# A change to a kernel

A Trainium2 kernel in raw Bass. Each change is traced through the code before it is run; then its result is given, and at the end why.

## The inputs

From the reference program:

~~~python
D_MODEL = 1024
BATCH = 1
SEQ = 256
DEPTH = 2
N_GROUPS = 4
GROUP_WIDTH = D_MODEL // N_GROUPS
D_MIX = N_GROUPS * GROUP_WIDTH
HEAD_DIM = 64
CHUNK = 64
EPS = 1e-6
MASK_VALUE = -1e30
MIN_POS = 1e-30
HA = GROUP_WIDTH // HEAD_DIM
DK_A = HEAD_DIM
DV_A = HEAD_DIM
HB = GROUP_WIDTH // HEAD_DIM
DK_B = HEAD_DIM // 2
DV_B = HEAD_DIM
GLA_GATE_RANK = 16
GLA_GATE_NORMALIZER = 16.0
HC = GROUP_WIDTH // HEAD_DIM
MLA_Q_RANK = 256
MLA_KV_RANK = 128
MLA_NOPE = 64
MLA_ROPE = 32
MLA_V = HEAD_DIM
ROPE_THETA = 10000.0
Q_BLOCK = 128
HD = GROUP_WIDTH // HEAD_DIM
DK_D = HEAD_DIM
DV_D = HEAD_DIM
GDN_CONV = 4
D_FF = 2816
FFN_CONV = 3
IN_SPLITS = (
    HA * DK_A, HA * DK_A, HA * DV_A, HA * DV_A,
    HB * DK_B, HB * DK_B, HB * DV_B, GLA_GATE_RANK, HB * DV_B,
    MLA_Q_RANK, MLA_KV_RANK, MLA_ROPE,
    HD * DK_D, HD * DK_D, HD * DV_D, HD, HD, HD * DV_D,
)
D_IN = sum(IN_SPLITS)
N_HEADS_A = 4
N_HEADS_B = 4
N_HEADS_C = 4
N_HEADS_D = 4
N_KV_D = 2
IDX_HEADS = 8
def setup_inputs(seed=0):
    out = dict(first_inputs(seed))
    for name, value in second_inputs(seed + 1).items():
        if name != "x":
            out[name + "_2"] = value
    return out
def setup_inputs(seed=0):
    import zlib
    import numpy as np
    out = dict(_drawn_inputs(seed))
    spreads = {}
    factors = {'lambda_k1_2': 4.733,
     'lambda_q2_2': 3.273,
     'lambda_k2_2': 3.541,
     'diff_subln_2': 46.564,
     'sinks_2': 32.013,
     'norm_post_mix_2': 4.28,
     'norm_pre_mlp_2': 4.3,
     'norm_post_mlp_2': 14.652,
     'b_forget_2': 26.36}
    for name, (base, spread) in spreads.items():
        noise = np.random.default_rng([zlib.crc32(name.encode()), seed]).standard_normal(out[name].shape)
        drawn = base * np.exp(spread * noise) if base else spread * noise
        out[name] = jnp.asarray(drawn.astype(out[name].dtype))
    for name, factor in factors.items():
        out[name] = (out[name] * factor).astype(out[name].dtype)
    return out
~~~

## The kernel

This version passes the check below. Parts that the changes do not touch are left out, as marked.

~~~python
from contextlib import ExitStack
import numpy as np
import concourse.bass as bass
from concourse import mybir
F32 = mybir.dt.float32
ALU = mybir.AluOpType
ACT = mybir.ActivationFunctionType
AX = mybir.AxisListType
P = 128
T = 256
NT = T // P
DM = 1024
# ... lines 13 to 15 left out
HD = 64
EPS = 1e-6
NEG = -1e30
LEVELS = (1, 2, 4, 8, 16, 32, 64, 128)
CHUNK = 64
# ... lines 21 to 24 left out
class Psum:
    def __init__(self, nc, ctx, banks):
        self.t = banks
        self.full = [ctx.enter_context(nc.semaphore(f"bank{b}_filled")) for b in range(8)]
        self.free = [ctx.enter_context(nc.semaphore(f"bank{b}_freed")) for b in range(8)]
# ... lines 30 to 40 left out
class LayerBanks:
    def __init__(self, psum, layer):
        self.psum, self.layer = psum, layer
    def place(self, name):
        return self.psum.at[self.layer, name]
    def claim(self, pe, name, bank=None):
        psum = self.psum
        assert (self.layer, name) not in psum.at, name
        b = psum.following() if bank is None else bank
        psum.uses[b] += 1
        psum.at[self.layer, name] = (b, psum.uses[b])
        if psum.uses[b] > 1:
            pe.wait_ge(psum.free[b], psum.uses[b] - 1)
        return psum.t[:, b, :]
# ... lines 55 to 60 left out
    def bank(self, name):
        return self.psum.t[:, self.place(name)[0], :]
    def pair(self, name, other):
        a, b = self.place(name)[0], self.place(other)[0]
        return self.psum.t[:, a:b + 1:b - a, 0:2 * P].rearrange("p g (a c) -> p g a c", c=P)
    def full_of(self, name):
        return self.psum.full[self.place(name)[0]]
    def filled(self, name):
        b, n = self.place(name)
        return self.psum.full[b], n
    def freed(self, name):
        assert (self.layer, name) not in self.psum.given_back, name
        self.psum.given_back.add((self.layer, name))
        return self.psum.free[self.place(name)[0]], 1
# ... lines 75 to 81 left out
class Signals:
    def __init__(self, nc, ctx, per_layer, earlier=None):
        shared = [n for n in per_layer if earlier and n in earlier.sem]
        self.sem = {n: earlier.sem[n] if n in shared else ctx.enter_context(nc.semaphore(n)) for n in per_layer}
# ... lines 86 to 89 left out
    def due(self, layer, name, n):
        return self.sem[name], self.base[name] + layer * self.per_layer[name] + n
# ... lines 92 to 94 left out
class Ring:
    def __init__(self, nc, ctx, entries, slots):
        self.t = slots
        self.full = [ctx.enter_context(nc.semaphore(f"slot{s}_filled")) for s in range(SLOTS)]
        self.free = [ctx.enter_context(nc.semaphore(f"slot{s}_freed")) for s in range(SLOTS)]
        self.taken = ctx.enter_context(nc.semaphore("slots_taken"))
        self.rounded = ctx.enter_context(nc.semaphore("panels_rounded"))
        self.subtracted = ctx.enter_context(nc.semaphore("panels_subtracted"))
# ... lines 103 to 109 left out
    def load(self, sp, n):
        name, source, k, c0, c1 = self.entries[n]
        if source is not None:
# ... lines 113 to 116 left out
            for rows, columns, part in parts_of(source):
                sp.dma_start(view[:, rows, columns], part).then_inc(self.full[n % SLOTS], 16)
# ... lines 119 to 135 left out
    def freed(self, name):
        return self.ring.free[self.number(name) % SLOTS], 1
# ... lines 138 to 143 left out
class Memory:
    def __init__(self, nc, ctx, tag, parts):
        with ExitStack() as plain:
            self.plain = {n: plain.enter_context(nc.sbuf_tensor(f"{tag}_{n}", [P, w], F32)) for n, w in parts.items()}
        self.other = {f"{tag}_{n}": ctx.enter_context(nc.sbuf_tensor(f"{tag}_{n}_rounded", [P, w], mybir.dt.float32r))
# ... lines 149 to 152 left out
    def rounded(self, ap):
        return bass.AP(tensor=self.other[ap.tensor.name], offset=ap.offset, ap=ap.ap)
def as_float32(ap):
    return ap.bitcast(F32)
# ... lines 157 to 162 left out
def firsts(a, c):
    return a.rearrange("p r (s c) -> p r s c", c=2 * c)[:, :, :, 0:c]
def seconds(a, c):
    return a.rearrange("p r (s c) -> p r s c", c=2 * c)[:, :, :, c:2 * c]
def packed(a, c):
    return a.rearrange("p r (s c) -> p r s c", c=c)
def shaped(ap, *shape):
    if len(shape) == 1:
        return ap
    names = "abcd"[:len(shape)]
    sizes = {n: s for n, s in zip(names[1:], shape[1:])}
    return ap.rearrange(f"p ({' '.join(names)}) -> p {' '.join(names)}", **sizes)
# ... lines 175 to 192 left out
    for name, part in parts.items():
        assert next(part, "over") == "over", name
TAIL_PANELS = 3
class Kit:
    def __init__(self, nc, ctx, x, columns, rounded, hT, mixT, ident, eps, stat, junk):
        self.nc = nc
        self.hi_and_lo = shaped(rounded(columns(0, 2 * KT * T)), 2, KT, T)
        self.x, self.columns, self.rounded, self.hT, self.mixT = x, columns, rounded, hT, mixT
        self.ident, self.eps, self.stat, self.junk = ident, eps, stat, junk
        self.used = []
        self.sems = {n: ctx.enter_context(nc.semaphore(n)) for n in (
# ... lines 204 to 206 left out
    def statistics_of_y(self, act, psum, event, t, names):
        A_, s, junk = self.nc.scalar.activation, self.stat, self.junk
        act.wait_ge(*psum.filled(names[0]))
        A_(junk, psum.bank(names[0]), ACT.Square, accum_out=s[:, t:t + 1]).then_inc(self.sems["y_squared"], 1)
# ... lines 211 to 214 left out
        A_(junk, psum.bank(names[1]), ACT.Square, accum_out=s[:, 4 + t:5 + t]).then_inc(self.sems["y_squared"], 1)
# ... lines 216 to 218 left out
        A_(s[:, 8 + t:9 + t], s[:, 6 + t:7 + t], ACT.Exp, scale=-0.5).then_inc(self.sems["y_rstd"], 1)
    def statistics_of_x(self, act, event, t, x_halves, spare):
        A_, s = self.nc.scalar.activation, self.stat
# ... lines 222 to 228 left out
        A_(s[:, 18 + t:19 + t], s[:, 16 + t:17 + t], ACT.Exp, scale=-0.5).then_inc(self.sems["rstd"], 1)
        act.drain()
        A_(spare[:, 2 * t + 1, :], self.x[:, t, 512:DM], ACT.Copy, scale=s[:, 18 + t:19 + t]).then_inc(self.sems["upper_scaled"], 1)
# ... lines 232 to 240 left out
    def round_upper_half(self, act, t):
        self.nc.scalar.activation(self.rounded(self.mixT[:, 4:8, t * P:(t + 1) * P]), self.hT[:, 4:8, t * P:(t + 1) * P],
                                  ACT.Copy).then_inc(self.sems["upper_rounded"], 1)
# ... lines 244 to 262 left out
        out, bank = self.hT[:, 0:4, t * P:(t + 1) * P], shaped(psum.bank(f"{name}_{t}0"), 4, P)
# ... lines 264 to 273 left out
        V, rounded, tokens = self.nc.vector, self.rounded, slice(t * P, (t + 1) * P)
# ... lines 275 to 282 left out
        V, rounded, tokens = self.nc.vector, self.rounded, slice(t * P, (t + 1) * P)
# ... lines 284 to 290 left out
    def mm(self, out, lhsT, rhs, start=True, stop=True):
        ins = self.nc.tensor.matmul(out, lhsT, rhs, start=start, stop=stop)
        if self.used:
            ins.then_inc(*self.used.pop(0))
        return ins
# ... lines 296 to 303 left out
        last = self.mm(out[:, 0:T], w[1], h[:, 0, :], False, False)
# ... lines 305 to 308 left out
        for freed in self.used:
# ... lines 310 to 326 left out
    def rows_by(self, pe, psum, ring, what, lhs, panel, t, after=None):
# ... lines 328 to 340 left out
    def down(self, pe, psum, ring, lhs, n_panels, wait_product, after):
        banks = [psum.claim(pe, f"y{i}") for i in range(4)]
        end = n_panels - 1
        def part(n, tiles):
# ... lines 345 to 376 left out
def shape_constants1():
# ... lines 378 to 387 left out
    pair = np.zeros((P, 2, P), np.float32)
# ... lines 389 to 405 left out
    row, col = i[:, None] % CHUNK, i[None, :CHUNK]
# ... lines 407 to 409 left out
    level = np.zeros((P, 7, CHUNK), np.float32)
# ... lines 411 to 417 left out
    spans, pairs, chosen = np.zeros((P, 9, P), np.float32), np.zeros((P, 5, P), np.float32), np.zeros((P, 5, CHUNK), np.float32)
    for n, half in enumerate(LEVELS[:-1]):
# ... lines 420 to 422 left out
        spans[:, n] = block & np.where(t_at >= half, (s_at >= half) & (s_at <= t_at), (s_at < half) & (s_at > t_at))
        if 1 < half < CHUNK:
            pairs[:, n - 1] = (s_ // half) == (t_ // half)
            chosen[:, n - 1] = np.eye(P, dtype=np.float32)[:, np.arange(P) % (2 * half) < half]
    spans[:, 7], spans[:, 8] = i[:, None] > i[None, :], i[:, None] <= i[None, :]
    put("spans", spans)
    put("pairs", pairs)
    put("chosen", chosen)
# ... lines 431 to 433 left out
def params1(a):
# ... lines 435 to 440 left out
    def rows(v):
        v = np.asarray(v)
        return np.broadcast_to(v, (P,) + v.shape)
# ... lines 444 to 463 left out
    return out
SIGNALS1 = {
    "o_sq": 3, "code": 1, "v_T": 2, "mla_sq": 1, "mla_c": 2, "mla_cn": 1, "rot_in": 2, "qT": 1, "kT": 2, "probs": 2, "PT": 3, "mla_v": 1, "l2_sq": 1,
    "g_ready": 1, "qk_norm": 1, "level_X": 5, "lmat": 1, "level_T": 5, "tok_D": 1, "uw": 3, "qe": 1, "state_D": 4, "v_new": 4, "mix_split": 5, "gT":
# ... lines 468 to 474 stand in the diff
UT = D_FF2 // P
IDX_HEADS = 8
TOPK = 64
# ... lines 478 to 516 left out
def params2(a):
# ... lines 518 to 523 left out
    def rows(v):
        v = np.asarray(v)
        return np.broadcast_to(v, (P,) + v.shape)
# ... lines 527 to 553 left out
def panels1(A, layer):
# ... lines 555 to 559 left out
    def rows_of(half, n):
        w = wout(512 * half, 512 * half + 512)
        return w[:, 2:6, :] if n else [(slice(0, 2), ALL, w[:, 0:2, :]), (slice(2, 4), ALL, w[:, 6:8, :])]
# ... lines 563 to 570 left out
    return f"{('gate', 'up')[j % 2]}{q}" if q < FT // 2 else f"down{j - FT + 2}"
def block1(nc, ctx, kit, banks, ring_all, A):
    rounded, hT, mixT = kit.rounded, kit.hT, kit.mixT
    buf = Area(kit.columns(FIELD1, FIELD1 + N_SMALL1), N_SMALL1)
# ... lines 575 to 580 stand in the diff
        return ring_all.of(f"1{layer}")
    def due_in(layer):
        return lambda name, n: S.due(layer, name, n)
    const = buf(N_CONST1 - N_CONST0)
    gain_rows = buf(DM)
    par = buf(DEPTH, N_COLS1)
    def C(name, rows=P):
        lo, hi = CONST1[name]
        return const[0:rows, lo - N_CONST0:hi - N_CONST0]
# ... lines 590 to 598 left out
    work = Area(kit.columns(2 * KT * T, FIELD1), FIELD1 - 2 * KT * T)
# ... lines 600 to 607 left out
    Tm, Um, NTm = (work(8, CHUNK) for _ in range(3))
    cth = shaped(work.tensor[:, at:work.at], 6, T)
    Xm = work(8, CHUNK)
    at = work.at
    lstr, lincT = (work(8, CHUNK) for _ in range(2))
# ... lines 613 to 628 left out
    for m, n_rows in (("B", 1), ("A", 2)):
        if m == "A":
            for_C = work.at
        g = G[m] = Group()
        g.name, g.R = m, n_rows
        g.q, g.k, g.lf = (work(n_rows, T) for _ in range(3))
        g.vT, g.gate = work(2, T), work(2, T)
# ... lines 636 to 654 stand in the diff
    vtokC = area(NT, GW)
    assert area.at <= 10 * T
    cn = cT
    area = Area(work.tensor[:, for_levels:], 8 * T)
# ... lines 659 to 661 left out
    PT = {(0, 0): area(4, P), (1, 0): turn(4, P), (1, 1): turn(4, P)}
    front, back = Area(kit.columns(2 * KT * T, BACK1), FT * T), Area(kit.columns(BACK1, FIELD1), FIELD1 - BACK1)
# ... lines 664 to 682 left out
    CHUNKS = [slice(0, CHUNK), slice(CHUNK, P)]
    def by_rows(g, l):
        return g.P[:, l % 2, :, :].rearrange("p (a g) c -> p g a c" if g.R == 2 else "p (g a) c -> p g a c", a=2)
    def by_chunk(a, n):
        return a.rearrange("p h (t c j) -> p h t c j", t=NT, j=CHUNK)[:, :, :, n, :]
    LEVEL_STEPS = len(LEVELS) + 3
# ... lines 689 to 710 left out
    def tensor(pe, layer, following):
        psum, ring, due = psum_of(layer), ring_of(layer), due_in(layer)
        mm, mm3, used = kit.mm, kit.mm3, kit.used
# ... lines 714 to 730 left out
        def project_first(n, beside=iter(())):
            psum.claim(pe, IN_USES[n][0])
            project_rows(n, slice(0, P), beside)
# ... lines 734 to 741 left out
        def project():
            read = []
            for n in range(FIRST):
                used.extend(read)
                last = project_rows(n, slice(P, T), project_ba(1) if n == FIRST - 1 else iter(()))
# ... lines 747 to 771 left out
        def head_norm(g, name, bank=None):
# ... lines 773 to 775 left out
        def gla(g, m):
# ... lines 777 to 782 left out
            pe.wait_ge(*due("log_f", m + 1))
            b = psum.claim(pe, g.name + "_lf")
            for t in range(NT):
                for r in range(g.R):
                    at = (t * g.R + r) * P
                    last = transpose(b[:, at:at + P], g.lf[:, r, t * P:(t + 1) * P])
            last.then_inc(psum.full_of(g.name + "_lf"), 1)
            pe.wait_ge(*due("v_T", m + 1))
            b = psum.claim(pe, g.name + "_vt")
            for t in range(NT):
                for p in range(2):
                    last = transpose(b[:, t * T + p * P:t * T + (p + 1) * P], g.vT[:, p, t * P:(t + 1) * P])
            last.then_inc(psum.full_of(g.name + "_vt"), 1)
# ... lines 796 to 815 stand in the diff
                    b = [psum.claim(pe, name, bank) for name, bank in zip(names, for_scores)]
                    if not l:
                        pe.wait_ge(*due("vtok", m + 1))
                    if l < n - 1:
                        c = LEVELS[l]
                        choice = kit.ident[:, 0:P:2] if c == 1 else kit.ident[:, 0:CHUNK] if c == CHUNK else chosen[:, l - 1, :]
                        for t in range(NT):
                            mm(b[0][CHUNK * t:CHUNK * (t + 1), 2 * P:4 * P], choice, g.vtok[:, t, :])
                    pe.wait_ge(*due("kq", n * m + l + 1))
                    for r in range(g.R):
                        for half in range(2):
                            rows, columns = slice(HD * half, HD * half + HD), slice(r, r + 1) if g.R == 2 else slice(0, 2)
                            last = mm(b[half][:, columns.start * P:columns.stop * P], g.K[rows, l % 2, r, :], g.Q[rows, l % 2, columns, :])
                            if r == g.R - 1:
                                last.then_inc(psum.full_of(names[half]), 1)
                if s >= 3:
                    l = s - 3
                    if l < n - 1:
                        pe.wait_ge(*due("masked", (n - 1) * m + l + 1))
                        vf = g.VF[:, l % 2, :]
                    else:
                        pe.wait_ge(*due("last_scores", m + 1))
                        vf = g.vtok[:, 0, :]
                    for h in range(4):
                        rows, p = slice(HD * (h % 2), HD * (h % 2) + HD), h // 2
                        out = seconds(o[:, p * T:(p + 1) * T].unsqueeze(1), LEVELS[l])[rows, 0]
# ... lines 842 to 848 stand in the diff
                        if g.R == 2:
                            last = mm(b[:, :], C("heads64"), g.qk[:, :, :])
                        else:
# ... lines 852 to 857 stand in the diff
            psum.let_go(held)
            yield
            yield
        def mla():
# ... lines 862 to 928 left out
        def gdn():
# ... lines 930 to 951 left out
            last.then_inc(psum.full_of("spans"), 1)
# ... lines 953 to 981 left out
            for n in range(1, 6):
# ... lines 983 to 985 left out
                pe.wait_ge(*due("level_U", n))
# ... lines 987 to 991 left out
            pe.wait_ge(*due("level_U", 6))
# ... lines 993 to 1112 left out
    def scalar(act, layer, prepare=None):
        psum, ring, due = psum_of(layer), ring_of(layer), due_in(layer)
        PAR = par_of(layer)
        A_ = nc.scalar.activation
        step = Chain(act, S["act"], layer * SIGNALS1["act"])
        def round_weights(*names):
            for name in names:
                raw = ring.wait(act, name)
                ring.wait_free(act, name + "_hi")
                A_(rounded(ring.view(name + "_hi")), raw, ACT.Copy).then_inc(ring_all.rounded, 1)
        def drain_bank(name, out, signal, rows=slice(0, P), part=slice(0, 512), func=ACT.Copy, scale=1.0):
            act.wait_ge(*psum.filled(name))
            A_(out, psum.bank(name)[rows, part], func, scale=scale).then_inc(*psum.freed(name))
            if signal:
                act.drain().then_inc(S[signal], 1)
        def post_norm(g, name):
# ... lines 1129 to 1134 left out
            A_(g.rs[:, :, :], g.rs[:, :, :], ACT.Exp, scale=-0.5).then_inc(S["o_rstd"], 1)
        def gla(g, m, step):
            if m == 0:
                act.wait_ge(*due("af_f", 1))
                A_(g.lf[:, :, :], g.lf[:, :, :], ACT.Ln)
                A_(g.spare, g.spare, ACT.Ln, scale=2.0 ** 40).then_inc(S["af_ln"], 1)
            else:
                act.wait_ge(*due("gk_abs", 1))
                step(A_(g.spare, g.spare, ACT.Exp, scale=-1.0))
# ... lines 1144 to 1161 stand in the diff
                    for half in range(2):
                        act.wait_ge(*psum.filled(f"{g.name}_scores{l}{half}"))
                    A_(by_rows(g, l), psum.pair(f"{g.name}_scores{l}0", f"{g.name}_scores{l}1"),
                       ACT.Copy).then_inc(*psum.freed(f"{g.name}_scores{l}0"))
                    act.drain().then_inc(*psum.freed(f"{g.name}_scores{l}1"))
                    act.drain().then_inc(S["last_scores"], 1)
# ... lines 1168 to 1172 left out
        def project():
# ... lines 1174 to 1189 left out
            drain_bank("a_g", a.gate[:, :, :], "gate_th", func=ACT.Tanh, scale=0.5)
# ... lines 1191 to 1197 left out
            A_(a.lf[:, :, :], shaped(psum.bank("a_f"), 2, T), ACT.Sigmoid)
# ... lines 1199 to 1202 left out
            drain_bank("a_i", a.vT[:, :, :], "v_T")
# ... lines 1204 to 1206 left out
            drain_bank("b_v", bb.vT[:, :, :], "v_T")
            yield
            drain_bank("code", code[0:16, :], "code", slice(0, 16), slice(0, T))
            yield
            yield
            drain_bank("c_q", cT[:, 0:2, :], "mla_c")
# ... lines 1213 to 1215 left out
            A_(cT[:, 2, :], psum.bank("c_kvr")[:, 0:T], ACT.Copy)
            A_(kr[64:96, :], psum.bank("c_kvr")[64:96, T:2 * T], ACT.Copy).then_inc(*psum.freed("c_kvr"))
# ... lines 1218 to 1220 left out
        def mla():
# ... lines 1222 to 1229 left out
            A_(crs[:, :, :], crs[:, :, :], ACT.Exp, scale=-0.5).then_inc(S["mla_rstd"], 1)
            yield
            yield
            for j in range(2):
                act.wait_ge(*psum.filled(f"qT{j}"))
                A_(qT[0:96, 2 * j:2 * j + 2, :], shaped(psum.bank(f"qT{j}"), 2, T)[0:96], ACT.Copy).then_inc(*psum.freed(f"qT{j}"))
                act.drain().then_inc(S["rot_in"], 1)
            drain_bank("c_v", vtokC[:, :, :], "mla_v")
# ... lines 1238 to 1247 left out
            for t in range(NT):
                for kt in range(t + 1):
                    drain_bank(f"c_pt{t}{kt}", PT[t, kt][:, :, :], "PT")
                yield
                yield
        def gdn(step):
# ... lines 1254 to 1266 left out
            A_(lrs[:, :, :], lrs[:, :, :], ACT.Exp, scale=-0.5).then_inc(S["l2_rstd"], 1)
            yield
            drain_bank("brow", erow[:, :, :], "erow", func=ACT.Exp)
            act.wait_ge(*due("b_small", 1))
            A_(sm["eb"][:, :, :], sm["b"][:, :, :], ACT.Exp)
            A_(sm["fd"][:, :, :], sm["bl"][:, :, :], ACT.Exp).then_inc(S["b_exp"], 1)
# ... lines 1273 to 1275 left out
            A_(lincT[:, :, :], lincT[:, :, :], ACT.Exp).then_inc(S["decays"], 1)
            yield
            yield
            drain_bank("nt", NTm[:, :, :], "nt")
            yield
            yield
            for n in range(1, 6):
                drain_bank(f"X{n}", Xm[:, :, :], "level_X")
                yield
                yield
            drain_bank("u", uD[:, :, :], "uw")
            for n in range(2):
                act.wait_ge(*psum.filled(f"w{n}"))
                A_(by_chunk(wT, n), shaped(psum.bank(f"w{n}")[:, 0:T], 2, NT, CHUNK), ACT.Copy).then_inc(*psum.freed(f"w{n}"))
# ... lines 1290 to 1305 left out
        A_(lb[:, 0:2 * DEPTH], lb[:, 0:2 * DEPTH], ACT.Exp).then_inc(S["lb_exp"], 1)
# ... lines 1307 to 1320 left out
        for j in range(FT + 1):
            if j < FT:
# ... lines 1323 to 1325 left out
                A_(gpad[:, j % 2, 2:2 + T], psum.bank(f"gate_{j}")[:, T:2 * T], ACT.Copy).then_inc(S["ff_gate"], 1)
                act.wait_ge(*psum.filled(f"up_{j}"))
                A_(gl[:, j, :], psum.bank(f"up_{j}")[:, T:2 * T], ACT.Copy).then_inc(S["ff_up"], 1)
                act.wait_ge(*due("ff_added", j + 1))
                A_(gcv[:, j % 2, 0, :], gpad[:, j % 2, 2:2 + T], ACT.Copy, scale=fw[:, j, 2:3]).then_inc(S["ff_scaled"], 1)
                if j < FT - 1:
                    round_weights(panel_at(j + 1))
            if j:
                act.wait_ge(*due("ff_prod", j))
                A_(rounded(gh[:, j - 1, :]), gcv[:, (j - 1) % 2, 2, :], ACT.Copy).then_inc(S["g_hi"], 1)
# ... lines 1336 to 1349 left out
    def vector(dve, layer, prepare=None):
        psum, ring, due = psum_of(layer), ring_of(layer), due_in(layer)
        PAR = par_of(layer)
        V = nc.vector
        step = Chain(dve, S["dve"], layer * SIGNALS1["dve"])
        def subtract_rounded(*names):
            for name in names:
                dve.wait_ge(*ring.rounded_by_act(name))
                V.tensor_tensor(rounded(ring.view(name)), ring.view(name), as_float32(rounded(ring.view(name + "_hi"))),
                                ALU.subtract).then_inc(ring_all.subtracted, 1)
        def split(hi, lo, a):
# ... lines 1361 to 1363 left out
            V.tensor_tensor(rounded(lo), a, as_float32(rounded(hi)), ALU.subtract)
# ... lines 1365 to 1376 left out
        def gla(g, m, step):
            if m:
                dve.wait_ge(*psum.filled("gk"))
                V.tensor_scalar(g.lf[:, 0, :], psum.bank("gk")[:, 0:T], PAR("b_gk"), None, ALU.add).then_inc(*psum.freed("gk"))
                dve.drain()
                dve.wait_ge(*psum.filled("c_kvr"))
                V.scalar_tensor_tensor(g.spare, g.lf, -1.0, g.lf, ALU.mult, ALU.max).then_inc(S["gk_abs"], 1)
                step(V.tensor_scalar(g.lf, g.lf, 0.0, None, ALU.min))
                yield
                dve.wait_ge(*due("gk_ln", 1))
                step(V.tensor_tensor(g.lf, g.lf, g.spare, ALU.subtract))
                V.tensor_scalar(g.lf, g.lf, 1.0 / 16.0, None, ALU.mult).then_inc(S["log_f"], 1)
            else:
                yield
                dve.wait_ge(*due("af_ln", 1))
                V.tensor_tensor(g.lf, g.spare, g.lf, ALU.add).then_inc(S["log_f"], 1)
            yield
            R = g.R
# ... lines 1395 to 1400 stand in the diff
            for s in range(LEVEL_STEPS):
                if 2 <= s < n + 1:
                    l = s - 2
                    if l >= 2:
                        dve.wait_ge(*due("weighed", n * m + l - 1))
                    mask = kit.ident if LEVELS[l] == 1 else C("heads64") if LEVELS[l] == CHUNK else pairs[:, l - 1, :]
                    names = [f"{g.name}_scores{l}{half}" for half in range(2)]
                    for name in names:
                        dve.wait_ge(*psum.filled(name))
                    V.tensor_tensor(by_rows(g, l), psum.pair(*names), mask.unsqueeze(1).unsqueeze(1).broadcast_to([P, 2, 2, P]),
                                    ALU.mult).then_inc(*psum.freed(names[1]))
                    V.tensor_copy(g.VF[:, l % 2, :], psum.bank(names[0])[:, 2 * P:4 * P]).then_inc(*psum.freed(names[0]))
# ... lines 1413 to 1421 stand in the diff
            dve.wait_ge(*psum.filled(name))
            V.tensor_tensor(g.oT, shaped(psum.bank(name), 2, T), g.vT, ALU.mult).then_inc(*psum.freed(name))
            dve.wait_ge(*psum.filled(g.name + "_o"))
            dve.drain()
# ... lines 1426 to 1431 left out
        def project(a, bb, lower, rest, step):
# ... lines 1433 to 1453 left out
            V.tensor_tensor(sm["x"], zb[:, :, 4:8], PAR("dt_bias").unsqueeze(1).broadcast_to([P, NT, 4]), ALU.add)
# ... lines 1455 to 1476 left out
            for r in range(2):
                V.tensor_scalar(a.k[:, r, :], a.k[:, r, :], rest[:, r:r + 1], None, ALU.mult)
                last = V.tensor_scalar(a.lf[:, r, :], a.lf[:, r, :], rest[:, r:r + 1], lower[:, r:r + 1], ALU.mult, ALU.add)
            step(last)
            step(V.tensor_scalar(a.spare, a.lf, 1e-30, 2.0 ** -40, ALU.max, ALU.min))
            V.tensor_scalar(a.lf, a.lf, 2.0 ** -40, None, ALU.max).then_inc(S["af_f"], 1)
# ... lines 1483 to 1489 left out
        def mla(step):
# ... lines 1491 to 1501 left out
            V.tensor_tensor(kT[64:96, :, :], rtmp[64:96, 1:2, :].broadcast_to([32, 4, T]),
                            rtmp[64:96, 2:3, :].broadcast_to([32, 4, T]), ALU.add).then_inc(S["kr_done"], 1)
# ... lines 1504 to 1510 left out
            for j in range(2):
                name = f"rot{j}"
                dve.wait_ge(*psum.filled(name))
                V.tensor_tensor(rtmp[0:96, 2 * j:2 * j + 2, :], shaped(psum.bank(name), 2, T)[0:96],
                                sin[0:96, :].unsqueeze(1).broadcast_to([96, 2, T]), ALU.mult).then_inc(*psum.freed(name))
# ... lines 1516 to 1518 left out
            for t in range(NT):
                n = P * (t + 1)
                of = Pr[t]
                for j, name in enumerate(("c_sc0",) if not t else ("c_sc10", "c_sc11")):
                    dve.wait_ge(*psum.filled(name))
                    heads = 512 // n
                    V.scalar_tensor_tensor(of[:, heads * j:heads * j + heads, :], shaped(psum.bank(name), heads, n), 96 ** -0.5,
                                           C("causal")[:, P - P * t:T].unsqueeze(1).broadcast_to([P, heads, n]), ALU.mult, ALU.add).then_inc(*psum.freed(name))
# ... lines 1527 to 1536 left out
            for t in range(NT):
# ... lines 1538 to 1542 left out
                V.tensor_tensor(rounded(mixT[:, 4:6, tokens]), o, as_float32(rounded(hT[:, 4:6, tokens])), ALU.subtract).then_inc(*psum.freed(f"c_o{t}"))
                dve.drain().then_inc(S["mix_split"], 1)
                yield
        def gdn(step):
# ... lines 1547 to 1576 left out
            dve.wait_ge(*psum.filled("spans"))
            spans = shaped(psum.bank("spans"), 8, CHUNK)
            V.tensor_tensor(lstr, spans, of_all(C("hide_strict")), ALU.add)
            V.tensor_tensor(lincT, spans, of_all(C("hide_incl")), ALU.add).then_inc(*psum.freed("spans"))
# ... lines 1581 to 1613 left out
            dve.drain().then_inc(S["level_U"], 1)
# ... lines 1615 to 1623 left out
            for n in range(1, 6):
# ... lines 1625 to 1628 left out
                if n < 5:
                    dve.wait_ge(*psum.filled(f"TX{n}"))
                    V.tensor_tensor(Tm, Tm, shaped(psum.bank(f"TX{n}"), 8, CHUNK), ALU.subtract).then_inc(*psum.freed(f"TX{n}"))
                    dve.drain().then_inc(S["level_T"], 1)
                dve.wait_ge(*psum.filled(f"UX{n}"))
                V.tensor_tensor(Um, Um, shaped(psum.bank(f"UX{n}"), 8, CHUNK), ALU.subtract).then_inc(*psum.freed(f"UX{n}"))
                dve.drain().then_inc(S["level_U"], 1)
# ... lines 1636 to 1638 left out
            for c in range(4):
                t, tok0 = c // 2, CHUNK * (c % 2)
                toks = slice(tok0, tok0 + CHUNK)
                for q in range(2):
# ... lines 1643 to 1646 left out
                    V.tensor_tensor(vn, un, shaped(psum.bank(name)[:, 0:P], 2, HD)[toks], ALU.subtract).then_inc(*psum.freed(name))
                dve.drain().then_inc(S["v_new"], 1)
                yield
                if c < 3:
                    name = f"su{c}"
                    dve.wait_ge(*psum.filled(name))
                    for q in range(2):
                        rows = slice(HD * q, HD * q + HD)
                        for hp in range(2):
                            last = V.scalar_tensor_tensor(SD[rows, c + 1, hp, :], SD[rows, c, hp, :], erow[rows, 2 * t + hp, tok0 + CHUNK - 1:tok0 + CHUNK],
# ... lines 1657 to 1662 left out
            for n in range(2):
# ... lines 1664 to 1666 left out
                V.tensor_tensor(by_chunk(oD.oT, n), by_chunk(oD.oT, n), shaped(psum.bank(name)[:, 0:T], 2, NT, CHUNK), ALU.add).then_inc(*psum.freed(name))
# ... lines 1668 to 1685 left out
                yield
        def split_h_in():
            for t in range(NT):
                kit.split_h_in(dve, 2 * layer, t, psum.filled(f"d_ba{t}"))
# ... lines 1690 to 1695 stand in the diff
        V.tensor_tensor(shaped(lb[:, 0:4], 2, DEPTH), lg, lb[:, 8:10].unsqueeze(2).broadcast_to([P, 2, DEPTH]),
                        ALU.subtract).then_inc(S["lb_max"], 1)
        dve.wait_ge(*due("lb_exp", 1))
        step(V.tensor_reduce(lb[:, 8:10], shaped(lb[:, 0:4], 2, DEPTH), AX.X, ALU.add))
# ... lines 1700 to 1725 left out
        def low_part(j):
            dve.wait_ge(*due("g_hi", j + 1))
            V.tensor_tensor(rounded(gl[:, j, :]), gcv[:, j % 2, 2, :], as_float32(rounded(gh[:, j, :])), ALU.subtract)
# ... lines 1729 to 1790 left out
def panels2(A, layer):
# ... lines 1792 to 1795 left out
    def columns(lo, hi):
# ... lines 1797 to 1821 left out
def block2(nc, ctx, kit, banks, ring_all, A, earlier, earlier_spare):
    rounded, hT, mixT, x = kit.rounded, kit.hT, kit.mixT, kit.x
    S = Signals(nc, ctx, SIGNALS2, earlier)
    const_in, small_in, positions_in, p_in, rows_in, tables_made, angles = (
        ctx.enter_context(nc.semaphore(f"b2_{n}")) for n in (
# ... lines 1827 to 1837 left out
    def C(name, rows=P):
        lo, hi = CONST2[name]
        return const[0:rows, lo:hi]
# ... lines 1841 to 1916 left out
    def tensor(pe, layer, following):
        psum, ring, due = psum_of(layer), ring_of(layer), due_in(layer)
        mm, mm3, used = kit.mm, kit.mm3, kit.used
# ... lines 1920 to 1928 left out
        def turn(i):
            name, _, width, tiles = ROPED[i]
            pe.wait_ge(*due("raw", i + 1))
            b = psum.claim(pe, name + "_rot")
            mm(b[:, 0:tiles * T], C(("rot64", "rot32")[width]), raw[:, i % 2, 0:tiles, :]).then_inc(psum.full_of(name + "_rot"), 1)
# ... lines 1934 to 1960 left out
        def project():
            waiting, read = [], []
            h = (rounded(mixT), rounded(hT))
            for n, (name, panel, kind, parts) in enumerate(IN_USES):
                if n == 0:
                    small = project_small(1)
                    for i in range(FIRST):
                        project_rows(i, slice(P, T), small if i else iter(())).then_inc(psum.full_of(IN_USES[i][0]), 1)
# ... lines 1969 to 2200 left out
    def scalar(act, layer):
        psum, ring, due = psum_of(layer), ring_of(layer), due_in(layer)
        A_ = nc.scalar.activation
        def round_weights(*names):
            for name in names:
                raw = ring.wait(act, name)
                ring.wait_free(act, name + "_hi")
                A_(rounded(ring.view(name + "_hi")), raw, ACT.Copy).then_inc(ring_all.rounded, 1)
        def drain_bank(name, out, signal, rows=slice(0, P), part=slice(0, 512)):
            act.wait_ge(*psum.filled(name))
            A_(out, psum.bank(name)[rows, part], ACT.Copy).then_inc(*psum.freed(name))
            act.drain().then_inc(S[signal], 1)
# ... lines 2213 to 2222 left out
        def project():
            yield
            for name, panel, kind, parts in IN_USES:
                if name in ROPED_AT:
# ... lines 2227 to 2230 left out
                    drain_bank(name, raw[:, i % 2, 0:tiles, :], "raw", part=slice(0, tiles * T))
                elif name in ("b_q", "b_k"):
                    drain_bank(name, qk[name], "copied")
                elif name in vtok:
                    drain_bank(name, vtok[name], "copied", part=slice(0, NT * parts[1]))
# ... lines 2236 to 2258 left out
        def turned_rows_of(i, t):
# ... lines 2260 to 2262 left out
            for kt in range(t + 1):
                drain_bank(f"{name}_pt{t}{kt}", PTs[i % 2][:, kt, :, t * P:(t + 1) * P], "PT")
        def attend(i):
# ... lines 2266 to 2274 left out
            if name == "c":
                drain_bank("c_o", oT, "c_oT")
# ... lines 2277 to 2282 left out
                A_(ors, ors, ACT.Exp, scale=-0.5).then_inc(S["o_rstd"], 1)
                yield
                yield
            else:
                drain_bank(name + "_o", qk[name + "_q"], "o_copied")
# ... lines 2288 to 2305 left out
        def turn_p():
            drain_bank("pT", pT_lo, "pT_in")
            yield
        act.wait_ge(*due("lam_sum", 1))
        A_(lam[:, 66:68], lam[:, 64:66], ACT.Exp).then_inc(S["lam_exp"], 1)
# ... lines 2311 to 2321 left out
        drain_bank("proj0", proj[:, 0, :], "proj_out")
# ... lines 2323 to 2326 left out
        drain_bank("proj1", proj[:, 1, :], "proj_out")
        round_weights("up1")
        for i in range(2, 4):
            drain_bank(f"proj{i}", proj[:, i, :], "proj_out")
        for c in range(UT // 2 + 1):
            if c < UT // 2:
                round_weights(f"up{c + 2}" if c + 2 < UT // 2 else f"down{c + 2 - UT // 2}")
                for half in range(2):
                    act.wait_ge(*psum.filled(f"ff{c}{half}"))
                    A_(gh[:, 2 * c + half, :], psum.bank(f"ff{c}{half}")[:, T:2 * T], ACT.Copy).then_inc(S["ff_half"], 1)
            if c:
                act.wait_ge(*due("ff_squared", c))
                A_(rounded(gh[:, 2 * c - 2:2 * c, :]), gl[:, 2 * c - 2:2 * c, :], ACT.Copy).then_inc(S["g_hi"], 1)
# ... lines 2340 to 2351 left out
        psum = psum_of(layer)
# ... lines 2353 to 2363 left out
    def vector(dve, layer):
        psum, ring, due = psum_of(layer), ring_of(layer), due_in(layer)
        PAR = par_of(layer)
        V = nc.vector
        def subtract_rounded(*names):
            for name in names:
                dve.wait_ge(*ring.rounded_by_act(name))
                V.tensor_tensor(rounded(ring.view(name)), ring.view(name), as_float32(rounded(ring.view(name + "_hi"))),
                                ALU.subtract).then_inc(ring_all.subtracted, 1)
# ... lines 2373 to 2394 left out
        def turn(i):
            name, out, width, tiles = ROPED[i]
            dve.wait_ge(*psum.filled(name + "_rot"))
            if i >= 2:
                dve.drain()
            sin = rope[:, width, 1:2, :].broadcast_to([P, tiles, T])
            V.tensor_tensor(turned[:, i % 2, 0:tiles, :], shaped(psum.bank(name + "_rot")[:, 0:tiles * T], tiles, T), sin,
                            ALU.mult).then_inc(*psum.freed(name + "_rot"))
            dve.wait_ge(*due("raw", i + 1))
            if not i:
                dve.wait_ge(tables_made, 1)
            V.tensor_tensor(out, raw[:, i % 2, 0:tiles, :], rope[:, width, 0:1, :].broadcast_to([P, tiles, T]), ALU.mult).then_inc(S["cosined"], 1)
            dve.drain()
            V.tensor_tensor(out, out, turned[:, i % 2, 0:tiles, :], ALU.add).then_inc(S["roped"], 1)
# ... lines 2409 to 2486 left out
        def forget():
# ... lines 2488 to 2491 left out
            V.tensor_tensor(fl["n"], fl["e"], fl["x"], ALU.subtract).then_inc(S["nlf"], 1)
# ... lines 2493 to 2549 left out
        def attend_d():
# ... lines 2551 to 2557 left out
            for t in range(NT):
# ... lines 2559 to 2563 left out
                V.tensor_tensor(rounded(mixT[:, 6:8, tokens]), o, as_float32(rounded(hT[:, 6:8, tokens])), ALU.subtract).then_inc(*psum.freed(f"d_o{t}"))
# ... lines 2565 to 2597 left out
        for c in range(UT // 2 + 1):
            if c < UT // 2:
                subtract_rounded(f"up{c + 2}" if c + 2 < UT // 2 else f"down{c + 2 - UT // 2}")
                for half in range(2):
                    part = gh[:, 2 * c + half, :]
                    dve.wait_ge(*due("ff_half", 2 * c + half + 1))
                    V.tensor_tensor(part, psum.bank(f"ff{c}{half}")[:, 0:T], part, ALU.add).then_inc(*psum.freed(f"ff{c}{half}"))
# ... lines 2605 to 2607 left out
            if c:
                dve.wait_ge(*due("g_hi", c))
                V.tensor_tensor(rounded(gl[:, 2 * c - 2:2 * c, :]), gl[:, 2 * c - 2:2 * c, :],
                                as_float32(rounded(gh[:, 2 * c - 2:2 * c, :])), ALU.subtract).then_inc(S["gT"], 1)
# ... lines 2612 to 2626 left out
        due, V = due_in(layer), nc.vector
# ... lines 2628 to 2651 left out
        for part in TWO_PI:
# ... lines 2653 to 2688 left out
def two_blocks(nc, A, out):
    with ExitStack() as ctx:
        x = shaped(ctx.enter_context(nc.sbuf_tensor("x_state", [P, NT * DM], F32))[:, :], NT, DM)
        memory = Memory(nc, ctx, "all", {
            "ring": SLOTS * KT * PANEL, "work": FIELD1, "rest": N_FIELD - FIELD1})
        def columns(lo, hi):
# ... lines 2695 to 2699 left out
        x_in = [ctx.enter_context(nc.semaphore(f"x_in{t}")) for t in range(NT)]
        x_out = ctx.enter_context(nc.semaphore("x_out"))
        ident_in = ctx.enter_context(nc.semaphore("ident_in"))
# ... lines 2703 to 2825 left out
~~~

## The check

Each version is built for the chip and then run in the instruction-level simulator with its race detector on. The run must end, and the outputs must be finite and agree with the reference within bounds. A version can fail by a data race, a semaphore race, a deadlock, NaN or inf, wrong values, a read of memory that it has not written, or a refusal by the build. The simulator fills memory that was never written with NaN and refuses most reads of bytes that still belong to an earlier tile.

## Change 1, to the kernel above

~~~diff
--- before.py
+++ after.py
@@ -468,7 +468,7 @@
     22, "oT_ready": 3, "o_rstd": 3, "af_f": 1, "af_ln": 1, "gk_abs": 1, "gk_ln": 1, "vtok": 2, "aq_tanh": 1, "af_sig": 1, "gate_th": 1, "bg_th": 1,
     "dz_th": 1, "mla_rstd": 1, "scores_max": 2, "exps": 2, "conv": 3, "conv_th": 3, "ba_in": 1, "ba_exp": 1, "conv_silu": 1, "l2_rstd": 1, "b_small":
     1, "b_exp": 1, "erow": 1, "hid": 1, "decays": 1, "nt": 1, "act": 2, "lb_max": 1, "lb_exp": 1, "ff_conv": 22, "ff_gate": 22, "ff_gelu": 22,
-    "kr_done": 1, "dve": 47, "log_f": 2, "lf_tok": 2, "e_ready": 16, "kq": 16, "masked": 14, "last_scores": 2, "weighed": 16, "level_U": 6,
+    "kr_done": 1, "dve": 47, "log_f": 2, "lf_tok": 2, "e_ready": 12, "lf_low": 2, "kq": 16, "masked": 14, "last_scores": 2, "weighed": 16, "level_U": 6,
     "ff_scaled": 22, "ff_prod": 22, "g_hi": 22, "ff_up": 22, "ff_added": 22,
 }
 D_FF2 = 4096
@@ -575,6 +575,7 @@
     S = Signals(nc, ctx, SIGNALS1)
     const_in, small_in, mla_in, rows_in = (
         ctx.enter_context(nc.semaphore(f"b1_{n}_in")) for n in ("constants", "columns", "mla_weights", "gain_rows"))
+    spans_rounded = ctx.enter_context(nc.semaphore("b1_spans_rounded"))
     def psum_of(layer):
         return banks.of(f"1{layer}")
     def ring_of(layer):
@@ -636,19 +637,19 @@
         g.qk = g.q
     g, bb_ = G["A"], G["B"]
     turn = Area(work.tensor[:, work.at:], work.width - work.at)
-    g.e, g.K, g.Q = turn(2, 2, T), turn(2, 2, P), turn(2, 2, P)
+    g.e, g.K, g.Q = turn(4, 2, T), turn(2, 2, P), turn(2, 2, P)
     g.spare = shaped(g.e.rearrange("p a b c -> p (a b c)")[:, 0:2 * T], 2, T)
     g.q_apart, g.qk, g.P, g.VF, g.vtok = g.q, turn(2, T), turn(2, 4, P), turn(2, GW), turn(NT, GW)
-    g.lf_tok = shaped(g.lf.rearrange("p a b -> p (a b)"), NT, 2 * P)
+    g.lf_tok, g.lf_low = shaped(g.lf.rearrange("p a b -> p (a b)"), NT, 2 * P), turn(NT, 2 * P)
     g.oT, g.sq, g.rs = g.k, g.lf, g.q
     turn.at = 0
     g = bb_
-    g.Q, g.e, g.K = turn(2, 2, P), turn(2, 1, T), turn(2, 1, P)
+    g.Q, g.e, g.K = turn(2, 2, P), turn(4, 1, T), turn(2, 1, P)
     whole = shaped(turn.tensor[:, 0:3 * 2 * T], 3, 2, T)
     g.oT, g.sq, g.rs = (whole[:, i] for i in range(3))
     turn.at = max(turn.at, 3 * 2 * T)
     g.q_apart, g.P, g.VF = turn(2, T), turn(2, 4, P), turn(2, GW)
-    g.lf_tok = shaped(g.lf.rearrange("p a b -> p (a b)"), NT, P)
+    g.lf_tok, g.lf_low = shaped(g.lf.rearrange("p a b -> p (a b)"), NT, P), turn(NT, P)
     g.spare, g.vtok = mixT[:, 4:5, :], hT[:, 4:6, :]
     area = Area(work.tensor[:, for_C:], work.width - for_C)
     qT, kT = area(4, T), area(4, T)
@@ -796,20 +797,24 @@
             yield
             for_o, for_span, *for_scores = held = psum.hold(4)
             for_scores.sort()
-            spans, chosen, n = shaped(C("spans"), 9, P), shaped(C("chosen"), 5, CHUNK), len(LEVELS)
+            spans, chosen, n = shaped(rounded(C("spans")), 9, P), shaped(C("chosen"), 5, CHUNK), len(LEVELS)
+            def span(pair, r):
+                name = f"{g.name}_span{pair}{r}"
+                b = psum.claim(pe, name, for_span)
+                for t in range(NT):
+                    levels = spans[:, 6:9:2, :] if pair == 3 and t else spans[:, 2 * pair:2 * pair + 2, :]
+                    out, columns = b[:, 2 * t * P:2 * (t + 1) * P], slice(r * P, (r + 1) * P)
+                    mm(out, rounded(g.lf_tok)[:, t, columns], levels, True, False)
+                    last = mm(out, rounded(g.lf_low)[:, t, columns], levels, False, True)
+                last.then_inc(psum.full_of(name), 1)
             for s in range(LEVEL_STEPS):
                 if s == 0:
-                    pe.wait_ge(*due("lf_tok", m + 1))
+                    pe.wait_ge(*due("lf_low", m + 1))
+                    pe.wait_ge(spans_rounded, 1)
                     o = psum.claim(pe, g.name + "_o", for_o)
-                    mm(o[:, :], shaped(C("spans"), 9, P)[0:1, 0, :], shaped(C("spans"), 9, P)[0:1, 0:4, :], True, False)
-                if s < n:
-                    name = f"{g.name}_span{s}"
-                    b = psum.claim(pe, name, for_span)
-                    for r in range(g.R):
-                        for t in range(NT):
-                            last = mm(b[:, r * T + t * P:r * T + (t + 1) * P], g.lf_tok[:, t, r * P:(r + 1) * P],
-                                      spans[:, s + (t if s == n - 1 else 0), :])
-                    last.then_inc(psum.full_of(name), 1)
+                    mm(o[:, :], spans[0:1, 0, :], spans[0:1, 0:4, :], True, False)
+                if s < n and not s % 2:
+                    span(s // 2, 0)
                 if 2 <= s < n + 2:
                     l = s - 2
                     names = [f"{g.name}_scores{l}{half}" for half in range(2)]
@@ -842,7 +847,7 @@
                         last = mm(out, vf[:, HD * h:HD * h + HD], packed(g.P[:, l % 2, h:h + 1, :], LEVELS[l])[:, 0], False, False)
                     last.then_inc(S["weighed"], 1)
                     if l == n - 1:
-                        nothing = mm(o[:, :], shaped(C("spans"), 9, P)[0:1, 0, :], shaped(C("spans"), 9, P)[0:1, 0:4, :], False, True)
+                        nothing = mm(o[:, :], spans[0:1, 0, :], spans[0:1, 0:4, :], False, True)
                         nothing.then_inc(psum.full_of(g.name + "_o"), 1)
                         name = g.name + "_diagonal"
                         b = psum.claim(pe, name, for_span)
@@ -852,6 +857,8 @@
                             for p in range(2):
                                 last = mm(b[:, p * T:(p + 1) * T], C("to_pair")[:, p * P:(p + 1) * P], g.qk[:, 0, :])
                         last.then_inc(psum.full_of(name), 1)
+                if s < n and not s % 2 and g.R == 2:
+                    span(s // 2, 1)
                 yield
             yield
             head_norm(g, g.name + "_ss", for_scores[0])
@@ -1144,18 +1151,21 @@
                 A_(g.spare, g.spare, ACT.Ln, bias=C("ones")[:, 0:1]).then_inc(S["gk_ln"], 1)
             yield
             yield
-            drain_bank(g.name + "_lf", g.lf_tok[:, :, :], "lf_tok", part=slice(0, NT * g.R * P))
+            act.wait_ge(*psum.filled(g.name + "_lf"))
+            A_(rounded(g.lf_tok), shaped(psum.bank(g.name + "_lf")[:, 0:NT * g.R * P], NT, g.R * P), ACT.Copy).then_inc(S["lf_tok"], 1)
             drain_bank(g.name + "_vt", g.vtok[:, :, :], "vtok")
             yield
             n = len(LEVELS)
             for s in range(LEVEL_STEPS):
-                if s < n:
-                    if s >= 2:
-                        act.wait_ge(*due("kq", n * m + s - 1))
-                    name = f"{g.name}_span{s}"
-                    act.wait_ge(*psum.filled(name))
-                    A_(g.e[:, s % 2, :, :], shaped(psum.bank(name)[:, 0:g.R * T], g.R, T), ACT.Exp).then_inc(*psum.freed(name))
-                    act.drain().then_inc(S["e_ready"], 1)
+                if s < n and not s % 2:
+                    if s >= 4:
+                        act.wait_ge(*due("kq", n * m + s - 2))
+                    for r in range(g.R):
+                        name = f"{g.name}_span{s // 2}{r}"
+                        act.wait_ge(*psum.filled(name))
+                        A_(g.e[:, s % 4:s % 4 + 2, r, :].rearrange("p l (t c) -> p l t c", c=P),
+                           shaped(psum.bank(name), NT, 2, P).rearrange("p t l c -> p l t c"), ACT.Exp).then_inc(*psum.freed(name))
+                        act.drain().then_inc(S["e_ready"], 1)
                 if s == n + 1:
                     l = n - 1
                     act.wait_ge(*due("weighed", n * m + l - 1))
@@ -1395,6 +1405,10 @@
             if m:
                 step(V.tensor_tensor(g.q_apart, g.q.broadcast_to([P, 2, T]), C("apart").unsqueeze(2).broadcast_to([P, 2, T]), ALU.mult))
             V.tensor_tensor(g.qk, g.q, g.k, ALU.mult)
+            dve.wait_ge(*due("lf_tok", m + 1))
+            V.tensor_tensor(rounded(g.lf_low), shaped(psum.bank(g.name + "_lf")[:, 0:NT * R * P], NT, R * P),
+                            as_float32(rounded(g.lf_tok)), ALU.subtract).then_inc(*psum.freed(g.name + "_lf"))
+            dve.drain().then_inc(S["lf_low"], 1)
             yield
             n = len(LEVELS)
             pairs = shaped(C("pairs"), 5, P)
@@ -1413,9 +1427,9 @@
                     dve.drain().then_inc(S["masked"], 1)
                 if s < n:
                     c = LEVELS[s]
-                    dve.wait_ge(*due("e_ready", n * m + s + 1))
-                    V.tensor_tensor(packed(g.K[:, s % 2], c), firsts(g.e[:, s % 2], c), firsts(g.k, c), ALU.mult)
-                    last = V.tensor_tensor(packed(g.Q[:, s % 2], c), seconds(g.q_apart, c), seconds(g.e[:, s % 2], c).broadcast_to([P, 2, P // c, c]), ALU.mult)
+                    dve.wait_ge(*due("e_ready", n * m + R * (s // 2 + 1)))
+                    V.tensor_tensor(packed(g.K[:, s % 2], c), firsts(g.e[:, s % 4], c), firsts(g.k, c), ALU.mult)
+                    last = V.tensor_tensor(packed(g.Q[:, s % 2], c), seconds(g.q_apart, c), seconds(g.e[:, s % 4], c).broadcast_to([P, 2, P // c, c]), ALU.mult)
                     last.then_inc(S["kq"], 1)
                 yield
             name = g.name + "_diagonal"
@@ -1690,6 +1704,7 @@
                 yield
         if not layer:
             dve.wait_ge(const_in, 16)
+            V.tensor_copy(rounded(C("spans")), C("spans")).then_inc(spans_rounded, 1)
         a, bb = G["A"], G["B"]
         lg = shaped(PAR("lb_logits"), 2, DEPTH)
         step(V.tensor_reduce(lb[:, 8:10], lg, AX.X, ALU.max))
~~~

### Trace

1. The hunks, in order.
- SIGNALS1: `e_ready` 16 to 12, new `lf_low` 2.
- New semaphore `spans_rounded`.
- Buffers: `g.e` gets 4 slots in both groups; new `g.lf_low` from `turn`.
- PE `gla`: `spans` becomes a float32r view; new `span(pair, r)`, two matmuls per token tile; waits on `lf_low` and `spans_rounded`; opening matmul of `o` reads the rounded view.
- The closing `nothing` matmul reads the rounded view.
- `span(s // 2, 1)` at the end of even steps for R == 2.
- ACT: rounded copy of `_lf` into `lf_tok`, no longer freeing the bank; Exp per pair and row; `kq` wait moved.
- DVE: `lf_low` subtraction, frees `_lf`.
- DVE: new `e_ready` count, slots `s % 4`.
- DVE layer 0: in-place rounding of `C("spans")`.

2. Signal counts. Group A (m=0, R=2, as `if m:` handles `gk` for B) has 4 pairs × 2 rows = 8 increments of `e_ready`; B has 4. The sum is 12, as declared. DVE waits `n*m + R*(s//2+1)`: A needs 2,2,4,4,6,6,8,8; B needs 9,9,10,10,11,11,12,12. The base 8 for B equals A's total. `lf_low` rises once per group, 2 a layer. `kq` remains 8 per group.

3. Slot reuse of `g.e`. At s=4 ACT writes slots 0,1, last read by DVE at s=0 and s=1. It waits `kq >= n*m + 2`, the increment of s=1. At s=6 it writes slots 2,3 and waits `n*m + 4`, the increment of s=3. At s=0 and s=2 the slots are fresh in this loop. The increment rides on the Q product, issued after the K product on the same queue. The write-after-read is covered.

4. Deadlock over `for_span`. For A, PE runs span(0,0) at s=0, then claims the bank for span(0,1) at the end of s=0, needing ACT's free of span00; ACT has no `kq` wait there. At s=2 PE claims for span(1,0), which needs the free of span01, then waits `kq >= 1`, which needs `e_ready >= 2`; both come from s=0 work. At s=4 PE fills span20; ACT first waits `kq >= 2`, produced by DVE at s=1. PE waits `kq >= 3` (DVE s=2, needing `e_ready >= 4` from span11, filled at the end of PE s=2). At s=6 ACT needs `kq >= 4` from DVE s=3, and DVE s=6 needs span31, issued after PE's step-6 waits on `kq >= 5` and `masked` 4, from DVE s=4 and s=5. Each wait points to an earlier step or to work that comes earlier in the same step, so the printed lines hold no cycle.

5. Accumulation flags and layout. `out` covers columns 0:256 for t=0 and 256:512 for t=1. Start at t=1 clears the bank's written-bits after t=0's group has ended, and the data remain. The bank is (t, l, c); ACT reads `shaped(bank, NT, 2, P)` rearranged to (l, t, c) and writes `g.e[:, slots, r, :]` as (l, t, c). The shapes agree. For pair 3, t=0 takes levels 6:8 and t=1 takes `6:9:2` = 6, 8, matching the old `s + t` at s=7.

6. Bank `_lf`. ACT reads it after `filled`, increments `lf_tok` on completion; DVE waits `lf_tok`, reads it and frees it. The two readers are serial. PE waits `lf_low`, behind a DVE drain. `rounded(g.lf_tok)` overlays `g.lf`, whose PE transposes completed before `_lf` was filled.

7. Space in `turn`. A grows from 5120 to 5120 + 1024 + 512 = 6656 columns; B from 3584 to 4096. `work.width` depends on `FIELD1`, which is left out, so no total can be formed. B's `e` now spans columns 512 to 1536, inside `whole`, and `K` moves to 1536:1792. The areas of A and B in `turn` also reuse bytes between groups, under orders set in lines left out.

8. Who owns the rounded name of `C("spans")`? `Memory.rounded` returns `bass.AP(tensor=self.other[ap.tensor.name], ...)`, a second tensor over the same bytes, built from `parts`: ring, work, rest. `const = buf(...)` comes from `kit.columns(FIELD1, ...)`, the `rest` part. Lines 149 to 152, which finish the constructor, are left out. The DVE writes `rounded(C("spans"))` before PE's first rounded read, and `pe.wait_ge(spans_rounded, 1)` orders them. The copy has same start for input and output, and 0/1 values round exactly. The count stays 1 for layer 1, where the bytes still hold the rounded write.

9. Other readers of `spans` under the plain name. The diff turns all printed plain reads into rounded ones. The `psum.full_of("spans")` line in `gdn` names a bank, and its matmul operands are left out. A plain reader there would be ordered only through other signals.

10. Readers after the rounded writes, under the plain names. `g.sq = g.lf` for A is written again under the plain name in head norm before reading. In layer 1 `a.lf` is written by Sigmoid under the plain name before it is read. `lf_low` is written and read under the rounded name only.

11. Legality of the float32r matmuls. The span matmuls have lhsT [128,128], rhs [128,2,128], N=256, full partitions: the same form as the `mm3` products with `T` columns. The opening matmul on `o` is different: `mm(o[:, :], spans[0:1, 0, :], spans[0:1, 0:4, :], True, False)` now has both operands float32r on one partition, K=1, M=128, N=512, formerly float32. Following matmuls into `o`, up to the closing `nothing`, are float32 with M=64. The Trainium skill, page "PSUM — Partial Sum Buffer", notes that float32r matmuls force the full column group, which M=128 satisfies. On a one-row float32r operand the Trainium skill does not say. Values: `spans[0, 0, :]` is level half=1, row s=0: for t_at ≥ 1 it needs s_at ≥ 1, false; otherwise s_at > t_at, false. The row is zero, so `o` starts at zero as before. This remains a build risk that the printed lines cannot settle.

12. Neighbours on DVE. The in-place copy follows `dve.wait_ge(const_in, 16)`, so the DMA write is ordered. The `lf_low` subtraction follows `g.qk` product, on disjoint bytes for A; for B `g.qk = g.q`, also disjoint from `lf_low`. It takes one PSUM input and one SBUF input. Does `lf_low` overlay a live buffer? For B it sits at 3840:4096 of `turn`; A's layout shifted too, and `turn` also hosts `PT[1,0]`, `PT[1,1]` allocated after B's `lf_low`, now at 4096:5120. Those PT buffers overlay A's `P` and `VF`, as they overlaid A's `P` before; their order across groups lies in left-out scheduling.

13. `g.spare` for A is the first 512 columns of `e`, unchanged. ACT's write to slots 2,3 touches bytes formerly `K`, `Q`, whose prior users are ordered by the layer chain.

14. Precision: hi plus lo reproduces log f to nearly float32, against exact 0/1 masks.

15. Weighing. Counts, slot reuse, bank hand-over and indices all close on printed lines. Among the open risks, none shown by a printed line, are the growth of `turn` and the K=1 float32r matmul (refusal), then shifted overlays (race). The riskiest new access is ACT's overwrite of `g.e` slots 0,1 at s=4, closed by `act.wait_ge(*due("kq", n * m + s - 2))`. The forecast is a pass.

Verdict before the run: it passes the check (chance of passing: 62 in 100).

### Result

The version passed the check. It also gave the right result on a Trainium2 chip.

## Why change 1 passed

A near version read memory that it had not written, or went out of bounds:

~~~text
RuntimeError: Attempt to read data for sbuf tensor all_rest (id: 9) accessed memory that's potentially conflicting with
  - all_rest_rounded (line 148, 
~~~

From that version to this one:

~~~diff
--- before.py
+++ after.py
@@ -813,5 +813,5 @@
                     pe.wait_ge(spans_rounded, 1)
                     o = psum.claim(pe, g.name + "_o", for_o)
-                    mm(o[:, :], shaped(C("spans"), 9, P)[0:1, 0, :], shaped(C("spans"), 9, P)[0:1, 0:4, :], True, False)
+                    mm(o[:, :], spans[0:1, 0, :], spans[0:1, 0:4, :], True, False)
                 if s < n and not s % 2:
                     span(s // 2, 0)
@@ -848,5 +848,5 @@
                     last.then_inc(S["weighed"], 1)
                     if l == n - 1:
-                        nothing = mm(o[:, :], shaped(C("spans"), 9, P)[0:1, 0, :], shaped(C("spans"), 9, P)[0:1, 0:4, :], False, True)
+                        nothing = mm(o[:, :], spans[0:1, 0, :], spans[0:1, 0:4, :], False, True)
                         nothing.then_inc(psum.full_of(g.name + "_o"), 1)
                         name = g.name + "_diagonal"
~~~

The easiest place to break was the new second name on the `spans` constants. `V.tensor_copy(rounded(C("spans")), C("spans"))` rewrites those bytes through the tensor that `Memory.rounded` takes from `self.other`. From then on the simulator counts them as belonging to `all_rest_rounded` and refuses a read through `all_rest`. This rule comes from the message and the check.

This version holds because the two zero matmuls into `o`, the opening `mm(o[:, :], spans[0:1, 0, :], spans[0:1, 0:4, :], True, False)` and the closing `nothing`, take their operands from `spans = shaped(rounded(C("spans")), 9, P)`. Both come after `pe.wait_ge(spans_rounded, 1)`.

The near version left both on `shaped(C("spans"), 9, P)`. It stopped with a read of `all_rest` "potentially conflicting with" `all_rest_rounded`. The message names no instruction; the reader is likely the opening matmul at `s == 0`, the first plain read after the wait. In the original kernel the same plain reads were safe because nothing wrote `spans` under the rounded name.

The masks are 0 or 1, and the wait also orders the near version's reads, so it would likely compute the same values on a chip (not run). This version was right on a chip.

The trace in hindsight. Steps 8 and 9 decided it: the rounded name gets a writer, and every printed plain read of `spans` moves to that name. Step 15 named the `g.e` overwrite as riskiest; the near version's fault lay in the `spans` reads instead.

Step 12 places the `PT` buffers at 4096:5120, which holds only if the lines left out before `turn(4, P)` take nothing from `turn`; this is assumed, not shown. On that same assumption "as they overlaid A's `P` before" is false: they stood at 3584:4608, over A's `VF` and `vtok`, while A's `P` was at 2560:3584. Step 7 is false in A's totals: with `GW` at 256 (the width copied into `g.VF`), A took 1024 + 512 + 512 + 512 + 1024 + 512 + 512 = 4608 columns of `turn` before the change and takes 6144 after it, not 5120 and 6656. B's 3584 and 4096 are right.

Steps 7, 8, 9, 10 and 12 rested on left-out lines. The pass settles the space in `turn`, the one-partition float32r matmul, the shifted overlays, and any plain reader of `spans` in `gdn`.

To carry over. When a change rewrites an SBUF region in place through its aliased float32r tensor, check that every later reader of those bytes, filler matmuls included, uses the aliased name until they are written again under the plain name, and is ordered after that write.
